# A change to a kernel

A Trainium2 kernel in Tile for eight cores. Each change is traced through the code before it is run; then its result is given, and at the end why.

## The inputs

From the reference program:

~~~python
D_MODEL = 1024
BATCH = 1
SEQ = 512
DEPTH = 2
CHUNK = 64
Q_BLOCK = 128
N_A_LAYERS = DEPTH // 2
N_B_LAYERS = DEPTH - N_A_LAYERS
CONV_WIDTH = 31
D_FF = 4 * D_MODEL
N_HEADS = 8
QK_NOPE_DIM = 128
QK_ROPE_DIM = 64
QK_HEAD_DIM = QK_NOPE_DIM + QK_ROPE_DIM
V_HEAD_DIM = 128
Q_LORA_RANK = 384
KV_LORA_RANK = 256
ROPE_BASE = 10000.0
RMS_EPS = 1e-6
LN_EPS = 1e-5
kernel_name = "yoco_conformer_conv_mla_hybrid"
_drawn_inputs = setup_float32
def setup_float32(seed: int = 0) -> dict:
    key = jax.random.key(0)
    ks = jax.random.split(key, 40)
    f32 = jnp.float32
    def nrm(k, shape, fan_in):
        return jax.random.normal(k, shape, f32) * (fan_in ** -0.5)
    def gain(k, shape):
        return 1.0 + 0.1 * jax.random.normal(k, shape, f32)
    def bias(k, shape):
        return 0.02 * jax.random.normal(k, shape, f32)
    D = D_MODEL
    return {
        "x": jax.random.normal(ks[0], (BATCH, SEQ, D), f32),
        "mix_pre_g": gain(ks[1], (DEPTH, D)),
        "mix_post_g": gain(ks[2], (DEPTH, D)),
        "ffn_pre_g": gain(ks[3], (DEPTH, D)),
        "ffn_post_g": gain(ks[4], (DEPTH, D)),
        "w_ff1": nrm(ks[5], (DEPTH, D, D_FF), D),
        "w_ff2": nrm(ks[6], (DEPTH, D_FF, D), D_FF),
        "conv_w_pw1": nrm(ks[7], (N_A_LAYERS, D, 2 * D), D),
        "conv_b_pw1": bias(ks[8], (N_A_LAYERS, 2 * D)),
        "conv_w_dw": nrm(ks[9], (N_A_LAYERS, CONV_WIDTH, D), CONV_WIDTH),
        "conv_b_dw": bias(ks[10], (N_A_LAYERS, D)),
        "conv_ln_g": gain(ks[11], (N_A_LAYERS, D)),
        "conv_ln_b": bias(ks[12], (N_A_LAYERS, D)),
        "conv_w_pw2": nrm(ks[13], (N_A_LAYERS, D, D), D),
        "conv_b_pw2": bias(ks[14], (N_A_LAYERS, D)),
        "mla_w_dq": nrm(ks[15], (N_B_LAYERS, D, Q_LORA_RANK), D),
        "mla_q_norm_g": gain(ks[16], (N_B_LAYERS, Q_LORA_RANK)),
        "mla_w_uq": nrm(ks[17], (N_B_LAYERS, Q_LORA_RANK, N_HEADS * QK_HEAD_DIM), Q_LORA_RANK),
        "mla_w_o": nrm(ks[18], (N_B_LAYERS, N_HEADS * V_HEAD_DIM, D), N_HEADS * V_HEAD_DIM),
        "kv_in_g": gain(ks[19], (D,)),
        "kv_w_dkv": nrm(ks[20], (D, KV_LORA_RANK), D),
        "kv_norm_g": gain(ks[21], (KV_LORA_RANK,)),
        "kv_w_kr": nrm(ks[22], (D, QK_ROPE_DIM), D),
        "kv_w_uk": nrm(ks[23], (KV_LORA_RANK, N_HEADS * QK_NOPE_DIM), KV_LORA_RANK),
        "kv_w_uv": nrm(ks[24], (KV_LORA_RANK, N_HEADS * V_HEAD_DIM), KV_LORA_RANK),
    }
def setup_float32(seed=0):
    import zlib
    import numpy as np
    out = dict(_drawn_inputs(seed))
    spreads = {}
    factors = {'conv_b_pw1': 2.948, 'conv_ln_b': 2.856, 'mla_q_norm_g': 3.893}
    for name, (base, spread) in spreads.items():
        noise = np.random.default_rng([zlib.crc32(name.encode()), seed]).standard_normal(out[name].shape)
        drawn = base * np.exp(spread * noise) if base else spread * noise
        out[name] = __import__('jax').numpy.asarray(drawn.astype(out[name].dtype))
    for name, factor in factors.items():
        out[name] = (out[name] * factor).astype(out[name].dtype)
    return out
def setup_inputs():
    return {k: jnp.asarray(v).astype(jnp.bfloat16) for k, v in setup_float32(0).items()}
~~~

## The kernel

This version passes the check below. Parts that the changes do not touch are left out, as marked.

~~~python
import numpy as np
import ml_dtypes
from concourse import mybir, bass
from concourse.libnrt import PhysicalAddress, get_dma_mask_from_physical, logical_to_physical_core_id
BF = mybir.dt.bfloat16
F32 = mybir.dt.float32
AF = mybir.ActivationFunctionType
OP = mybir.AluOpType
GRP = [list(range(8))]
ALL8 = ("core_a", "core_b", "hbm")
NARM = 128
RMS_EPS = 1e-6
LN_EPS = 1e-5
def input_shard_spec():
    return {
        "w_ff1": (None, None, "hbm"),
        "w_ff2": (None, "hbm", None),
        "conv_w_dw": (None, None, ALL8),
        "conv_b_dw": (None, ALL8),
        "mla_w_uq": (None, None, "hbm"),
        "mla_w_o": (None, "hbm", None),
        "kv_w_uk": (None, "hbm"),
        "kv_w_uv": (None, "hbm"),
    }
# ... lines 25 to 31 left out
        pa = PhysicalAddress.from_phys(ph, node_id=node)
        out.append((r, ph, pa.rid, pa.pnc, get_dma_mask_from_physical(arm.pa.phys, ph)))
    return rank, out
def eight(m):
    bits = [e for e in range(16) if m >> e & 1]
    return sum(1 << e for e in bits[-8:])
C_C, C_S, C_SEL, C_CT, C_ST, C_MR, C_QI = 0, 64, 128, 192, 320, 448, 960
C_PM = 1088
C_W = 1090
def core_tables():
# ... lines 42 to 44 left out
    C = np.concatenate([cos, cos], 1)
    S = np.concatenate([-sin, sin], 1)
# ... lines 47 to 65 left out
def kernel(tc, ins, outs):
    nc = tc.nc
    V, A, G, T = nc.vector, nc.scalar, nc.gpsimd, nc.tensor
# ... lines 69 to 71 left out
    with tc.manual_schedule(), tc.sbuf_pool(name="sb", bufs=1) as pool, tc.sbuf_pool(name="wts", bufs=4) as wp, \
            tc.psum_pool(name="ps", bufs=8) as pp:
        def bank():
            return pp.tile([128, 512], F32, name="bk", tag="bk")
        def tbank():
            return pp.tile([128, 8, 128], BF, name="bk", tag="bk")
        def t8():
            return pool.tile([128, 4096], BF, name="t8", tag="t8", bufs=2)[:]
        def small(name, w=1):
            return pool.tile([128, w], F32, name=name)
        ex_u = pool.tile([128, 8, 128], BF, name="ex_u")
        ex_f = [[pool.tile([128, 512], BF, name=f"ex_f{l}{h}") for h in range(2)] for l in range(2)]
        ex_o = [pool.tile([128, 512], BF, name=f"ex_o{h}") for h in range(2)]
        ex_l = pool.tile([128, 3, 8, 64], BF, name="ex_l")
        ex_h = [pool.tile([128, 3, 512], BF, name=f"ex_h{h}") for h in range(2)]
        scr_w = pool.tile([128, 512], BF, name="scr_w")
        V.memset(scr_w[:], 1.0)
        for h in range(2):
            V.memset(ex_h[h][:], 0.0)
        def warm(n, w=512, b=None):
            wb = bank() if b is None else b
            for _ in range(n):
                T.matmul(wb[:, 0:w], scr_w[:, 0:128], scr_w[:, 0:w], start=True, stop=True)
# ... lines 95 to 97 left out
        def after(i, f):
            tc.add_manual_dep(i.ins, f.ins.name,
                              mybir.DependencyInfo(mybir.DependencyClass.Sync, mybir.DependencyReason.DATA), reason="order")
        def hold(f):
            held.append(f)
        def load(dst, src, depth=4):
            i = nc.sync.dma_start(out=dst, in_=src)
            while held:
                after(i, held.pop())
            if len(chain) >= depth:
                tc.add_manual_dep(i.ins, chain[-depth].name,
                                  mybir.DependencyInfo(mybir.DependencyClass.Sync, mybir.DependencyReason.DATA),
                                  reason="queue depth")
            chain.append(i.ins)
        def tiny(dst, src):
            nc.sync.dma_start(out=dst, in_=src)
        ident = pool.tile([128, 128], BF, name="ident")
        xt = t8().rearrange("p (t d) -> p t d", t=4)
        RA_MP = 0
        R_MP, R_FP, R_KV, R_LG, R_LB, R_QN, R_KN = 0, 8, 24, 32, 40, 48, 51
        vecsA = pool.tile([8, 128], BF, name="vecsA")
        vecs1 = pool.tile([3, 128], BF, name="vecs1")
        vecsT = pool.tile([31, 128], BF, name="vecsT")
        vecsB = pool.tile([53, 128], BF, name="vecsB")
        nc.sync.dma_start(out=xt[:, 0, :], in_=x[0, 0:128, :])
        A.dma_start(out=vecsA[:], in_=ins["mix_pre_g"][0].rearrange("(k c) -> k c", c=128))
        A.dma_start(out=ident[:], in_=ident_d[:, :])
        A.dma_start(out=vecsT[:], in_=ins["conv_w_dw"][0])
# ... lines 126 to 129 left out
        G.dma_start(out=vecs1[0:2, :],
                    in_=ins["conv_b_pw1"][0].rearrange("(s c) -> s c", s=2)[:, bass.ds(gpid * 128, 128)])
        wpw1 = pool.tile([128, 2048], BF, name="t4", tag="t4", bufs=1)[:].rearrange("p (k c) -> p k c", k=8)
# ... lines 133 to 135 left out
        tab = pool.tile([128, C_W], BF, name="tab")
        x_own = pool.tile([128, 1024], BF, name="x_own")
        bpw2 = pool.tile([1, 1024], BF, name="bpw2")
        wpw2 = [wp.tile([128, 4, 1024], BF, name="w2", tag="w2") for _ in range(2)]
# ... lines 140 to 146 left out
        gbr = pool.tile([128, 1024], BF, name="gbr")
# ... lines 148 to 152 left out
        tiny(bpw2[:], ins["conv_b_pw2"][:, :])
        gb = {}
        def load_gb(name, src):
            gb[name] = pool.tile([128, 1024], BF, name="gb", tag="gb", bufs=2)
            load(gb[name][:], src.partition_broadcast(128))
        load_gb("mpost0", ins["mix_post_g"][0])
        w1c, w2c = [[], []], [[], []]
        def load_w1(l, c):
            w = wp.tile([128, 8, 512], BF, name="w1", tag="w1")
            src = ins["w_ff1"][l, :, c * 512:(c + 1) * 512].rearrange("(k p) c -> p k c", p=128)
            for k in range(0, 8, 2):
                load(w[:, k:k + 2, :], src[:, k:k + 2, :])
            w1c[l].append(w)
        def load_w2(l, c, k0=0, k1=4):
            if k0 == 0:
                w2c[l].append(wp.tile([128, 4, 1024], BF, name="w2", tag="w2"))
            src = ins["w_ff2"][l, c * 512:(c + 1) * 512, :].rearrange("(k p) c -> p k c", p=128)
            for k in range(k0, k1):
                load(w2c[l][c][:, k, :], src[:, k, :])
        load_w1(0, 0)
        with tc.collective(replica_groups=GRP, shared_outs=shared, sems=10) as cc:
            def pair_send(sends):
                for arm in tc.SwitchCoreId([mybir.EngineType.Pool], n=NARM):
                    rank, ps = peers(arm)
                    r, ph, rid, pnc, m = ps[rank ^ 1]
                    for dst, src, sem in sends:
                        cc.remote_dma(dst[:], src[:], remote_sem=sem, pid=pnc, routing_id=rid, dma_engine_mask=m)
                for dst, src, sem in sends:
                    cc.wait_inc(sem, 16, acquire=[dst[:]])
            mh = small("mh")
            V.memset(mh[:], -0.5)
            ones = pool.tile([128, 128], BF, name="ones")
            V.memset(ones[:], 1.0)
            onesD = pool.tile([128, 128], BF, name="onesD")
            V.memset(onesD[:], 1.0 / 1024)
            up = pool.tile([128, 544], BF, name="up")
            V.memset(up[:, 0:32], 0.0)
            scr = pool.tile([128, 1024], BF, name="scr")
            scr2 = pool.tile([128, 1024], BF, name="scr2")
            def rsq(dst, src, scale, eps, w=1):
                tmp = pool.tile([128, w], F32, name="rsqt", tag="rsqt", bufs=4)
                V.tensor_scalar(tmp[:], src, scale, eps, OP.mult, OP.add)
                G.tensor_tensor(dst, tmp[:], mh[:], OP.pow)
            ident32 = pool.tile([128, 32], BF, name="ident32")
# ... lines 197 to 204 left out
            tapb = pool.tile([128, 31], BF, name="tapb")
            diag = pool.tile([128, 31, 32], BF, name="diag")
# ... lines 207 to 210 left out
            us = pool.tile([128, 8, 128], BF, name="us")
            crs = [pool.tile([128, 512], BF, name=f"crs{r}") for r in range(4)]
            xb = {}
            def xtrans(t):
                bs = xb[t] = [tbank()] if t < 3 else [tbank(), tbank()]
                for k in (range(8) if t < 3 else (4, 5, 6, 7, 0, 1, 2, 3)):
                    T.transpose(bs[k // 4 % len(bs)][:, k, :], xt[:, t, k * 128:(k + 1) * 128], ident[:])
            def gain_evac(t, k0, k1, b):
                V.tensor_tensor(xT[:, k0:k1, t * 128:(t + 1) * 128], b[:, k0:k1, :],
                                vA[:, RA_MP + k0:RA_MP + k1].unsqueeze(2).broadcast_to([128, k1 - k0, 128]), OP.mult)
            def xsq(t):
                A.activation(scr[:], xt[:, t, :], AF.Square, accum_out=ssq[:, t:t + 1])
            def xrs(t):
                rsq(rs[:, t:t + 1], ssq[:, t:t + 1], 1.0 / 1024, RMS_EPS)
            rdg = pool.tile([128, 4, 128], BF, name="rdg")
            def rdiag(t):
                V.tensor_scalar(rdg[:, t, :], ident[:], rs[:, t:t + 1], None, OP.mult)
            Rb = pool.tile([128, 512], F32, name="Rb")
            def rrow(hf):
                b = bank()
                for t in (2 * hf, 2 * hf + 1):
                    T.matmul(b[:, (t % 2) * 128:(t % 2 + 1) * 128], ones[:], rdg[:, t, :], start=True, stop=True)
                A.activation(Rb[:, hf * 256:hf * 256 + 256], b[:, 0:256], AF.Copy)
            pb1 = {}
            def pw1(hf, s):
                b = pb1[hf, s] = bank()
                for k in range(8):
                    T.matmul(b[:, 0:256], wpw1[:, k, s * 128:(s + 1) * 128], xT[:, k, hf * 256:hf * 256 + 256],
                             start=(k == 0), stop=(k == 7))
            ths = {}
            def glu_gate(hf):
                th = ths[hf] = pool.tile([128, 256], F32, name="th", tag="th", bufs=2)
                V.tensor_tensor(th[:], pb1[hf, 1][:, 0:256], Rb[:, hf * 256:hf * 256 + 256], OP.mult)
            def glu_sig(hf):
                A.activation(ths[hf][:], ths[hf][:], AF.Tanh, bias=bgH[:], scale=0.5)
                V.tensor_scalar(ths[hf][:], ths[hf][:], 0.5, 0.5, OP.mult, OP.add)
            def glu_out(hf):
                at = pool.tile([128, 256], F32, name="at", tag="at", bufs=2)
                V.tensor_tensor(at[:], pb1[hf, 0][:, 0:256], Rb[:, hf * 256:hf * 256 + 256], OP.mult)
                V.scalar_tensor_tensor(up[:, 30 + hf * 256:286 + hf * 256], at[:], v1[:, 0:1], ths[hf][:],
                                       OP.add, OP.mult)
# ... lines 252 to 263 left out
            def conv_evac():
                for r in range(4):
                    if r % 2 == 0:
                        V.tensor_copy(crs[r][:], cr[r][:])
                    else:
                        A.activation(crs[r][:], cr[r][:], AF.Copy)
            def conv_out():
                fins = [bank(), bank()]
                for r in range(4):
                    for hf in range(2):
                        T.matmul(fins[hf][32 * r:32 * r + 32, 0:256], ident32[:], crs[r][:, hf * 256:hf * 256 + 256],
                                 start=True, stop=True, skip_group_check=True, tile_position=(0, 32 * r))
                for hf in range(2):
                    o_ = us[:, 4 * hf:4 * hf + 4, :].rearrange("p (j d) t -> p j d t", d=2)
                    i_ = fins[hf][:, 0:256].rearrange("p (j t) -> p j t", j=2).unsqueeze(2).broadcast_to([128, 2, 2, 128])
                    if hf == 0:
                        hold(V.tensor_scalar(o_, i_, v1[:, 2:3], None, OP.add))
                    else:
                        A.activation(o_, i_, AF.Identity, bias=v1[:, 2:3])
# ... lines 283 to 338 left out
            dgg = pool.tile([128, 8, 128], BF, name="dgg")
            for k in range(8):
                V.tensor_scalar(dgg[:, k, :], ident[:], vH[:, k:k + 1], None, OP.mult)
            conv_evac()
            warm(4)
            conv_out()
            cc.remote_dma_broadcast_einops(ex_u[:], us[:], remote_sem=cc.sems[0], rearrange="R p S f -> S p R f")
            for c in range(1, 4):
                load_w1(0, c)
            for c in range(2):
                load_w2(0, c)
            mr2 = pool.tile([128, 2], BF, name="mr2")
            mrow = pool.tile([128, 128], BF, name="mrow")
            V.memset(mrow[:], 0.0)
            m = [bank(), bank()]
            for h in range(2):
# ... lines 355 to 359 left out
            sq = pool.tile([128, 8, 128], BF, name="sq")
# ... lines 361 to 365 left out
            for k in range(8):
                T.matmul(e2_p[:, 0:1], sq[:, k, :], onesD[:, 0:1], start=(k == 0), stop=(k == 7))
            lst = small("lst", 6)
            V.tensor_copy(lst[:, 0:1], mean_p[:, 0:1])
            V.tensor_scalar(lst[:, 1:2], lst[:, 0:1], lst[:, 0:1], -1.0, OP.mult, OP.mult)
            V.tensor_scalar(lst[:, 1:2], lst[:, 1:2], LN_EPS, None, OP.add)
            V.tensor_scalar(lst[:, 2:3], e2_p[:, 0:1], lst[:, 1:2], LN_EPS, OP.add, OP.max)
            G.tensor_tensor(lst[:, 3:4], lst[:, 2:3], mh[:], OP.pow)
            dgl = pool.tile([128, 128], BF, name="dg", tag="dg", bufs=2)
            V.tensor_scalar(dgl[:], ident[:], lst[:, 3:4], None, OP.mult)
            V.tensor_tensor(mr2[:, 1:2], lst[:, 3:4], lst[:, 0:1], OP.mult)
            rl_p, mr_p = bank(), bank()
            warm(4)
            T.matmul(rl_p[:, 0:128], ones[:], dgl[:], start=True, stop=True)
            T.matmul(mr_p[0:2, 0:128], mr2[:], ident[:], start=True, stop=True)
            rln = pool.tile([128, 128], BF, name="rln")
            V.tensor_copy(rln[:], rl_p[:, 0:128])
            A.activation(mrow[0:2, :], mr_p[0:2, 0:128], AF.Copy)
            warm(2)
            yn = pool.tile([128, 8, 128], BF, name="yn")
            sl = pool.tile([128, 8, 128], BF, name="sl")
            tn = pool.tile([128, 8, 128], BF, name="tn")
# ... lines 388 to 391 left out
            for g2 in range(2):
                ks_ = slice(g2 * 4, g2 * 4 + 4)
                for k in range(g2 * 4, g2 * 4 + 4):
                    o_ = zps[g2][:, (k % 4) * 128:(k % 4 + 1) * 128]
                    T.matmul(o_, dgg[:, k, :], yn[:, k, :], start=True, stop=False)
                    T.matmul(o_, gbr[:, k * 128:(k + 1) * 128], mrow[:], start=False, stop=True)
                A.activation(tn[:, ks_].rearrange("p k c -> p (k c)"), zps[g2][:], AF.Tanh)
                V.scalar_tensor_tensor(sl[:, ks_].rearrange("p k c -> p (k c)"), tn[:, ks_].rearrange("p k c -> p (k c)"), 1.0,
                                       zps[g2][:], OP.add, OP.mult)
            warm(1)
            for h in range(2):
                for k in range(8):
                    T.matmul(m[h][:], sl[:, k, :], wpw2[k // 4][:, k % 4, h * 512:(h + 1) * 512], start=False, stop=(k == 7))
            wdq = pool.tile([128, 8, 384], BF, name="wdq")
            wuq = pool.tile([128, 3, 768], BF, name="wuq")
            wuv = pool.tile([128, 2, 512], BF, name="wuv")
# ... lines 408 to 426 left out
            uqr = pool.tile([128, 3, 4, 64], BF, name="uqr")
            uqs = pool.tile([128, 3, 4, 64], BF, name="uqs")
            ukT = pool.tile([128, 4, 256], BF, name="ukT")
            class Post:
                def __init__(self, name, m, h_in, g, e2):
                    self.name, self.m, self.h_in, self.g, self.e2 = name, m, h_in, g, e2
                    self.st = small(name + "s", 8)
                    self.mg = pool.tile([128, 1024], BF, name="mg", tag="mg", bufs=2)
                    self.hT = None
                    self.n = 0
                def pieces(self, ids):
                    for i in ids:
                        b, c0, w = self.m[i]
                        A.activation(scr[:, c0:c0 + w], b, AF.Square, accum_out=self.st[:, i:i + 1])
                    for i in ids:
                        b, c0, w = self.m[i]
                        self.acc(i)
                        V.tensor_tensor(self.mg[:, c0:c0 + w], b, gb[self.g][:, c0:c0 + w], OP.mult)
                def acc(self, i):
                    st = self.st
                    V.tensor_scalar(st[:, 4 + self.n:5 + self.n], st[:, i:i + 1], 1.0 / 1024,
                                    self.e2 if self.n == 0 else st[:, 3 + self.n:4 + self.n], OP.mult, OP.add)
                    self.n += 1
                    if self.n == len(self.m):
                        G.tensor_tensor(st[:, 3:4], st[:, 3 + self.n:4 + self.n], mh[:], OP.pow)
                def base(self):
                    self.hT = [bank(), bank()]
                    for k in range(8):
                        T.matmul(self.hT[k // 4][:, (k % 4) * 128:(k % 4 + 1) * 128], self.h_in[:, k * 128:(k + 1) * 128], ident[:],
                                 start=(k % 4 == 0), stop=False, skip_group_check=True)
                def trans(self):
                    dg = pool.tile([128, 128], BF, name="dg", tag="dg", bufs=2)
                    V.tensor_scalar(dg[:], ident[:], self.st[:, 3:4], None, OP.mult)
                    for k in (4, 5, 6, 7, 0, 1, 2, 3):
                        T.matmul(self.hT[k // 4][:, (k % 4) * 128:(k % 4 + 1) * 128], self.mg[:, k * 128:(k + 1) * 128], dg[:],
                                 start=False, stop=True, skip_group_check=True)
                def evac(self, name, row, engs):
                    hT = pool.tile([128, 8, 128], BF, name="hT", tag="hT", bufs=2)
                    for i in range(2):
                        if row is None:
                            o_ = hT[:, i * 4:i * 4 + 4, :].rearrange("p k c -> p (k c)")
                            if engs[i] == "V":
                                V.tensor_copy(o_, self.hT[i][:])
                            else:
                                A.activation(o_, self.hT[i][:], AF.Copy)
                        elif engs[i] == "V":
                            V.tensor_tensor(hT[:, i * 4:i * 4 + 4, :], self.hT[i][:].rearrange("p (k c) -> p k c", k=4),
                                            vT[:, row + i * 4:row + i * 4 + 4].unsqueeze(2).broadcast_to([128, 4, 128]), OP.mult)
                        else:
                            for k in range(i * 4, i * 4 + 4):
                                A.activation(hT[:, k, :], self.hT[i][:, (k % 4) * 128:(k % 4 + 1) * 128], AF.Copy,
                                             scale=vT[:, row + k:row + k + 1])
                    return hT
                def new_h(self):
                    hn = pool.tile([128, 1024], BF, name="hn", tag="hn", bufs=3)
                    for h in range(2):
                        ss = slice(h * 512, h * 512 + 512)
                        V.scalar_tensor_tensor(hn[:, ss], self.mg[:, ss], self.st[:, 3:4], self.h_in[:, ss], OP.mult, OP.add)
                    self.h = hn
                    return hn
                def stat(self, name):
                    st = small(name, 3)
                    for h in range(2):
                        A.activation(scr[:, h * 512:h * 512 + 512], self.h[:, h * 512:h * 512 + 512], AF.Square,
                                     accum_out=st[:, (0, 2)[h]:(1, 3)[h]])
                    V.tensor_scalar(st[:, 1:2], st[:, 0:1], 1.0 / 1024, RMS_EPS, OP.mult, OP.add)
                    V.tensor_scalar(st[:, 1:2], st[:, 2:3], 1.0 / 1024, st[:, 1:2], OP.mult, OP.add)
                    return st
            def evac_out(ps, engs="VA"):
                sb = pool.tile([128, 512], BF, name="sb", tag="sb", bufs=3)
                w = 512 // len(ps)
                for i, b in enumerate(ps):
                    if engs[i] == "V":
                        f = V.tensor_copy(sb[:, i * w:i * w + w], b)
                    else:
                        f = A.activation(sb[:, i * w:i * w + w], b, AF.Copy)
                return sb, f
            def pair_add(ps, ex):
                w = 512 // len(ps)
                for i, b in enumerate(ps):
                    T.matmul(b, ident[:], ex[:, i * w:i * w + w], start=False, stop=True, skip_group_check=True)
            def out_banks():
                bs = [bank(), bank(), bank()]
                pa = [bs[0][:]]
                pb = [bs[1][:, 0:256], bs[2][:, 0:256]]
                return pa, pb, [(bs[0][:], 0, 512), (bs[1][:, 0:256], 512, 256), (bs[2][:, 0:256], 768, 256)]
            def ffn(l, P0, hT, sems):
                h = P0.new_h()
                st = P0.stat(f"fst{l}")
                e2 = small(f"e2{l}")
                V.tensor_scalar(e2[:], st[:, 1:2], st[:, 1:2], RMS_EPS, OP.mult, OP.mult)
                r = pool.tile([128, 16, 128], BF, name="r", tag="r")
                for c in range(4):
                    b = bank()
                    for jj in range(4):
                        for k in (4, 5, 6, 7, 0, 1, 2, 3):
                            T.matmul(b[:, jj * 128:(jj + 1) * 128], w1c[l][c][:, k, jj * 128:(jj + 1) * 128], hT[:, k, :],
                                     start=(k == 4), stop=(k == 3))
                    rr = pool.tile([128, 512], F32, name="rr", tag="rr", bufs=2)
                    A.activation(rr[:], b[:], AF.Relu)
                    V.tensor_tensor(r[:, c * 4:c * 4 + 4, :].rearrange("p k c -> p (k c)"), rr[:], rr[:], OP.mult)
                pa, pb, pieces = out_banks()
                P1 = Post(f"pf{l}", pieces, h, f"fpost{l}", e2[:])
                for j in range(16):
                    T.matmul(pa[0], r[:, j, :], w2c[l][j // 4][:, j % 4, 0:512], start=(j == 0), stop=(j == 15))
                sa, _ = evac_out(pa)
                if l == 0:
                    for k in range(8):
                        V.tensor_scalar(wkv[:, k, :], wkv[:, k, :], vT[:, R_KV + k:R_KV + k + 1], None, OP.mult)
                        V.tensor_scalar(wdq[:, k, :], wdq[:, k, :], vT[:, R_MP + k:R_MP + k + 1], None, OP.mult)
                for j in range(16):
                    for i in range(2):
                        T.matmul(pb[i], r[:, j, :], w2c[l][j // 4][:, j % 4, 512 + i * 256:768 + i * 256],
                                 start=(j == 0), stop=(j == 15))
                sb, f = evac_out(pb)
                pair_send([(ex_f[l][0], sa, cc.sems[sems]), (ex_f[l][1], sb, cc.sems[sems + 1])])
                if l == 0:
                    hold(f)
                    for k in range(4):
                        load(wo[:, k], osrc[:, k])
                    load_gb("mpost1", ins["mix_post_g"][1])
                    load_w1(1, 0)
                    load_w1(1, 1)
                    P1.base()
                pair_add(pa, ex_f[l][0])
                P1.pieces([0])
                if l == 0:
                    for k in range(3):
                        G.tensor_copy(uqs[:, k, :, 0:32], wq4[:, k, :, 160:192])
                        G.tensor_copy(uqs[:, k, :, 32:64], wq4[:, k, :, 128:160])
                        A.activation(uqr[:, k], wq4[:, k, :, 128:192], AF.Copy)
                    tb = tbank()
                    for hh in range(4):
                        for k in range(2):
                            T.transpose(tb[:, hh * 2 + k, :], wuk[:, k, hh * 128:(hh + 1) * 128], ident[:])
                    warm(3)
                pair_add(pb, ex_f[l][1])
                P1.pieces([1, 2])
                if l == 0:
                    A.activation(ukT[:].rearrange("p h c -> p (h c)"), tb[:].rearrange("p k c -> p (k c)"), AF.Copy)
                    warm(6)
                return P1
            eps0 = RMS_EPS
            P0 = Post("p0", [(m[0][:], 0, 512), (m[1][:], 512, 512)], x_own, "mpost0", eps0)
            P0.base()
            P0.pieces([0])
            P0.pieces([1])
            warm(5)
            P0.trans()
            warm(2)
            hT = P0.evac("hT0", R_FP, "VA")
            P1 = ffn(0, P0, hT, 1)
            P1.trans()
            warm(2)
            hkv = hq = P1.evac("hkv", None, "VA")
            KO = (4, 5, 6, 7, 0, 1, 2, 3)
            kv, qsm, cq, lt, qn, qr = (bank() for _ in range(6))
# ... lines 584 to 590 left out
            for k in KO:
                T.matmul(qsm[:, 0:1], hsq[:, k, :], onesD[:, 0:1], start=(k == 4), stop=(k == 3))
            for j in range(3):
                for k in range(8):
                    T.matmul(cq[:, j * 128:(j + 1) * 128], wdq[:, k, j * 128:(j + 1) * 128], hq[:, k, :], start=(k == 0), stop=(k == 7))
            ks = small("ks", 6)
            q_ = ks[:, 0:1]
            ckv = pool.tile([128, 384], BF, name="ckv")
            krt = small("krt", 128)
            A.activation(scr2[:, 0:256], kv[:, 0:256], AF.Square, accum_out=ks[:, 2:3])
            V.tensor_scalar(q_, qsm[:, 0:1], RMS_EPS, None, OP.add)
            V.tensor_scalar(ks[:, 3:4], q_, RMS_EPS, None, OP.mult)
            V.tensor_scalar(ks[:, 1:2], ks[:, 2:3], 1.0 / 256, ks[:, 3:4], OP.mult, OP.add)
            G.tensor_tensor(ks[:, 5:6], q_, mh[:], OP.pow)
            G.tensor_tensor(ks[:, 4:5], ks[:, 1:2], mh[:], OP.pow)
            A.activation(ckv[:, 0:256], kv[:, 0:256], AF.Copy)
            V.tensor_tensor(krt[:, 0:64], kv[:, 256:320], tab[:, C_C:C_C + 64], OP.mult)
            V.tensor_tensor(krt[:, 64:96], kv[:, 288:320], tab[:, C_S:C_S + 32], OP.mult)
            V.tensor_tensor(krt[:, 96:128], kv[:, 256:288], tab[:, C_S + 32:C_S + 64], OP.mult)
            V.tensor_tensor(ckv[:, 256:384].rearrange("p (d c) -> p d c", d=2),
                            krt[:, 0:64].unsqueeze(1).broadcast_to([128, 2, 64]),
                            krt[:, 64:128].unsqueeze(1).broadcast_to([128, 2, 64]), OP.add)
            sel2 = pool.tile([128, 2, 64], BF, name="sel2")
            for i in (1, 0):
                V.tensor_scalar(sel2[:, i, :], tab[:, C_SEL:C_SEL + 64], ks[:, 4 + i:5 + i], None, OP.mult)
            for k in (2, 0, 1):
                T.matmul(lt[:, k * 64:(k + 1) * 64], ckv[:, k * 128:(k + 1) * 128], sel2[:, k // 2, :], start=True, stop=True)
            lsrc = pool.tile([128, 3, 64], BF, name="lsrc")
            for k in range(2):
                V.tensor_scalar(lsrc[:, k, :], lt[:, k * 64:(k + 1) * 64], vT[:, R_KN + k:R_KN + k + 1], None, OP.mult)
            hold(V.tensor_copy(lsrc[:, 2, :], lt[:, 128:192]))
            cc.remote_dma_broadcast_einops(ex_l[:], lsrc[:], remote_sem=cc.sems[3], repeat="R p k f -> S p k R f")
            load_w1(1, 2)
            load_w1(1, 3)
            load_w2(1, 0)
            load_gb("fpost1", ins["ffn_post_g"][1])
            load_w2(1, 1, 0, 1)
            cqT = pool.tile([128, 3, 128], BF, name="cqT")
            cqs = pool.tile([128, 3, 128], BF, name="cqs")
# ... lines 630 to 644 left out
            qnT = pool.tile([128, 4, 128], BF, name="qnT")
# ... lines 646 to 652 left out
            qlT = pool.tile([128, 4, 2, 128], BF, name="qlT")
            for g2 in range(2):
                for i in range(4):
                    hh, k = g2 * 2 + i // 2, i % 2
                    T.matmul(ql[g2][:, i * 128:(i + 1) * 128], ukT[:, hh, k * 128:(k + 1) * 128], qnT[:, hh, :], start=True, stop=True)
                A.activation(qlT[:, g2 * 2:g2 * 2 + 2].rearrange("p a b c -> p (a b c)"), ql[g2][:], AF.Copy)
            for hh in range(4):
                T.matmul(sc[hh][:], tab[:, C_QI:C_QI + 128], tab[:, C_MR:C_MR + 512], start=True, stop=False)
            qrt = pool.tile([128, 2, 2, 128], F32, name="qrt")
            for i, c0 in enumerate((C_CT, C_ST)):
                V.tensor_tensor(qrt[:, i], qr[:, i * 256:(i + 1) * 256].rearrange("p (r c) -> p r c", r=2),
                                tab[:, c0:c0 + 128].unsqueeze(1).broadcast_to([128, 2, 128]), OP.mult)
            qrT = pool.tile([128, 2, 128], BF, name="qrT")
            V.tensor_tensor(qrT[:], qrt[:, 0], qrt[:, 1], OP.add)
            lat = ex_l[:].rearrange("p k r c -> p k (r c)")
            nmx = small("nmx", 16)
            pv = t8()
            P = pv[:, 0:2048].rearrange("p (h c) -> p h c", h=4)
            PT = pv[:, 2048:4096].rearrange("p (h t c) -> p h t c", h=4, t=4)
            vv = pool.tile([128, 2048], BF, name="t4", tag="t4", bufs=1)[:].rearrange("p (k c) -> p k c", k=4)
            oT = pool.tile([128, 4, 128], BF, name="oT")
            vps = {}
            def score(hh):
                b = sc[hh]
                for k in range(2):
                    T.matmul(b[:], qlT[:, hh, k, :], lat[:, k, :], start=False, stop=False)
                pl = slice((hh % 2) * 64, (hh % 2) * 64 + 64)
                T.matmul(b[:], qrT[pl, hh // 2, :], lat[pl, 2, :], start=False, stop=True)
            def smax(hh):
                b = sc[hh]
                V.tensor_reduce(nmx[:, hh:hh + 1], b[:], mybir.AxisListType.X, OP.max)
                V.tensor_scalar(nmx[:, 4 + hh:5 + hh], nmx[:, hh:hh + 1], qs[:, 3:4], None, OP.mult)
                A.activation(P[:, hh, :], b[:], AF.Exp, bias=nmx[:, 4 + hh:5 + hh], scale=qs[:, 2:3], accum_out=nmx[:, 8 + hh:9 + hh])
            def vproj(t):
                b = vps[t] = bank()
                for k in range(2):
                    T.matmul(b[:], lat[:, k, t * 128:(t + 1) * 128], wuv[:, k, :], start=(k == 0), stop=(k == 1))
            def vevac(t):
                A.activation(vv[:, t, :], vps[t][:], AF.Copy)
            dgs = {}
            def norm(hh):
                V.reciprocal(nmx[:, 12 + hh:13 + hh], nmx[:, 8 + hh:9 + hh])
                dg = dgs[hh] = pool.tile([128, 128], BF, name="dgp", tag="dgp", bufs=4)
                V.tensor_scalar(dg[:], ident[:], nmx[:, 12 + hh:13 + hh], None, OP.mult)
            pts, ob = {}, {}
            def ptmm(hh):
                b = pts[hh] = bank()
                for t in range(4):
                    T.matmul(b[:, t * 128:(t + 1) * 128], P[:, hh, t * 128:(t + 1) * 128], dgs[hh][:], start=True, stop=True)
            def ptev(hh, eng):
                o_ = PT[:, hh].rearrange("p t c -> p (t c)")
                if eng == "V":
                    V.tensor_copy(o_, pts[hh][:])
                else:
                    A.activation(o_, pts[hh][:], AF.Copy)
            def pvmm(hh):
                ob[hh] = bank()
                for t in range(4):
                    T.matmul(ob[hh][:, 0:128], vv[:, t, hh * 128:(hh + 1) * 128], PT[:, hh, t, :],
                             start=(t == 0), stop=(t == 3))
            def pvev(hh, eng):
                src = ob[hh][:, 0:128]
                if eng == "V":
                    V.tensor_copy(oT[:, hh], src)
                else:
                    A.activation(oT[:, hh], src, AF.Copy)
# ... lines 719 to 752 left out
            pvev(3, "A")
            pa, pb, pieces = out_banks()
            P2 = Post("p2", pieces, h1, "mpost1", RMS_EPS)
            for hh in range(4):
                T.matmul(pa[0], oT[:, hh, :], wo[:, hh, 0:512], start=(hh == 0), stop=(hh == 3))
            sa, _ = evac_out(pa, "A")
            for i in range(2):
                for hh in range(4):
                    T.matmul(pb[i], oT[:, hh, :], wo[:, hh, 512 + i * 256:768 + i * 256], start=(hh == 0), stop=(hh == 3))
            sb, f = evac_out(pb, "VV")
            pair_send([(ex_o[0], sa, cc.sems[4]), (ex_o[1], sb, cc.sems[5])])
            hold(f)
            load_w2(1, 1, 1, 4)
            load_w2(1, 2)
            load_w2(1, 3)
            P2.base()
            warm(5)
            pair_add(pa, ex_o[0])
            P2.pieces([0])
            warm(2)
            pair_add(pb, ex_o[1])
            P2.pieces([1, 2])
            warm(6)
            P2.trans()
            warm(2)
            hT = P2.evac("hT1", R_FP + 8, "VA")
            P3 = ffn(1, P2, hT, 6)
            h3 = P3.new_h()
            fsem = (cc.sems[8], cc.sems[9])
            flags = small("flags", 4)
            for arm in tc.SwitchCoreId([mybir.EngineType.Pool], n=NARM):
                rank, ps = peers(arm)
# ... lines 785 to 803 left out
~~~

## The check

Each version is built for the chip and then run in the instruction-level simulator with its race detector on. The run must end, and the outputs must be finite and agree with the reference within bounds. A version can fail by a data race, a semaphore race, a deadlock, NaN or inf, wrong values, a read of memory that it has not written, or a refusal by the build. The simulator fills memory that was never written with NaN and refuses most reads of bytes that still belong to an earlier tile. Tile gives a tile its slot at its first write; tiles of one tag take their slots in the order in which the code first writes them, while other ready work may be reordered; a deadlock over slots is found when the kernel is built.

## Change 1, to the kernel above

~~~diff
--- before.py
+++ after.py
@@ -80,8 +80,8 @@
         def small(name, w=1):
             return pool.tile([128, w], F32, name=name)
         ex_u = pool.tile([128, 8, 128], BF, name="ex_u")
-        ex_f = [[pool.tile([128, 512], BF, name=f"ex_f{l}{h}") for h in range(2)] for l in range(2)]
-        ex_o = [pool.tile([128, 512], BF, name=f"ex_o{h}") for h in range(2)]
+        ex_f = [[pool.tile([128, (768, 256)[h]], BF, name=f"ex_f{l}{h}") for h in range(2)] for l in range(2)]
+        ex_o = [pool.tile([128, (768, 256)[h]], BF, name=f"ex_o{h}") for h in range(2)]
         ex_l = pool.tile([128, 3, 8, 64], BF, name="ex_l")
         ex_h = [pool.tile([128, 3, 512], BF, name=f"ex_h{h}") for h in range(2)]
         scr_w = pool.tile([128, 512], BF, name="scr_w")
@@ -157,12 +157,13 @@
             load(gb[name][:], src.partition_broadcast(128))
         load_gb("mpost0", ins["mix_post_g"][0])
         w1c, w2c = [[], []], [[], []]
-        def load_w1(l, c):
-            w = wp.tile([128, 8, 512], BF, name="w1", tag="w1")
+        def load_w1(l, c, k0=0, k1=8):
+            if k0 == 0:
+                w1c[l].append(wp.tile([128, 8, 512], BF, name="w1", tag="w1"))
+            w = w1c[l][c]
             src = ins["w_ff1"][l, :, c * 512:(c + 1) * 512].rearrange("(k p) c -> p k c", p=128)
-            for k in range(0, 8, 2):
+            for k in range(k0, k1, 2):
                 load(w[:, k:k + 2, :], src[:, k:k + 2, :])
-            w1c[l].append(w)
         def load_w2(l, c, k0=0, k1=4):
             if k0 == 0:
                 w2c[l].append(wp.tile([128, 4, 1024], BF, name="w2", tag="w2"))
@@ -179,6 +180,10 @@
                         cc.remote_dma(dst[:], src[:], remote_sem=sem, pid=pnc, routing_id=rid, dma_engine_mask=m)
                 for dst, src, sem in sends:
                     cc.wait_inc(sem, 16, acquire=[dst[:]])
+            tsw = small("tsw", 2)
+            V.memset(tsw[:], 1.0)
+            def act_set(f):
+                A.activation(tsw[:, 0:1], tsw[:, 1:2], f)
             mh = small("mh")
             V.memset(mh[:], -0.5)
             ones = pool.tile([128, 128], BF, name="ones")
@@ -342,6 +347,7 @@
             conv_evac()
             warm(4)
             conv_out()
+            act_set(AF.Sqrt)
             cc.remote_dma_broadcast_einops(ex_u[:], us[:], remote_sem=cc.sems[0], rearrange="R p S f -> S p R f")
             for c in range(1, 4):
                 load_w1(0, c)
@@ -370,17 +376,19 @@
             V.tensor_scalar(lst[:, 1:2], lst[:, 0:1], lst[:, 0:1], -1.0, OP.mult, OP.mult)
             V.tensor_scalar(lst[:, 1:2], lst[:, 1:2], LN_EPS, None, OP.add)
             V.tensor_scalar(lst[:, 2:3], e2_p[:, 0:1], lst[:, 1:2], LN_EPS, OP.add, OP.max)
-            G.tensor_tensor(lst[:, 3:4], lst[:, 2:3], mh[:], OP.pow)
+            A.activation(lst[:, 3:4], lst[:, 2:3], AF.Sqrt)
+            act_set(AF.Tanh)
             dgl = pool.tile([128, 128], BF, name="dg", tag="dg", bufs=2)
-            V.tensor_scalar(dgl[:], ident[:], lst[:, 3:4], None, OP.mult)
-            V.tensor_tensor(mr2[:, 1:2], lst[:, 3:4], lst[:, 0:1], OP.mult)
+            V.reciprocal(lst[:, 4:5], lst[:, 3:4])
+            V.tensor_scalar(dgl[:], ident[:], lst[:, 4:5], None, OP.mult)
+            V.tensor_tensor(mr2[:, 1:2], lst[:, 0:1], lst[:, 4:5], OP.mult)
             rl_p, mr_p = bank(), bank()
             warm(4)
             T.matmul(rl_p[:, 0:128], ones[:], dgl[:], start=True, stop=True)
             T.matmul(mr_p[0:2, 0:128], mr2[:], ident[:], start=True, stop=True)
             rln = pool.tile([128, 128], BF, name="rln")
             V.tensor_copy(rln[:], rl_p[:, 0:128])
-            A.activation(mrow[0:2, :], mr_p[0:2, 0:128], AF.Copy)
+            V.tensor_copy(mrow[0:2, :], mr_p[0:2, 0:128])
             warm(2)
             yn = pool.tile([128, 8, 128], BF, name="yn")
             sl = pool.tile([128, 8, 128], BF, name="sl")
@@ -399,6 +407,7 @@
                 V.scalar_tensor_tensor(sl[:, ks_].rearrange("p k c -> p (k c)"), tn[:, ks_].rearrange("p k c -> p (k c)"), 1.0,
                                        zps[g2][:], OP.add, OP.mult)
             warm(1)
+            act_set(AF.Sqrt)
             for h in range(2):
                 for k in range(8):
                     T.matmul(m[h][:], sl[:, k, :], wpw2[k // 4][:, k % 4, h * 512:(h + 1) * 512], start=False, stop=(k == 7))
@@ -433,22 +442,16 @@
                     self.st = small(name + "s", 8)
                     self.mg = pool.tile([128, 1024], BF, name="mg", tag="mg", bufs=2)
                     self.hT = None
-                    self.n = 0
-                def pieces(self, ids):
-                    for i in ids:
-                        b, c0, w = self.m[i]
-                        A.activation(scr[:, c0:c0 + w], b, AF.Square, accum_out=self.st[:, i:i + 1])
-                    for i in ids:
-                        b, c0, w = self.m[i]
-                        self.acc(i)
-                        V.tensor_tensor(self.mg[:, c0:c0 + w], b, gb[self.g][:, c0:c0 + w], OP.mult)
-                def acc(self, i):
+                def piece(self, i):
+                    b, c0, w = self.m[i]
                     st = self.st
-                    V.tensor_scalar(st[:, 4 + self.n:5 + self.n], st[:, i:i + 1], 1.0 / 1024,
-                                    self.e2 if self.n == 0 else st[:, 3 + self.n:4 + self.n], OP.mult, OP.add)
-                    self.n += 1
-                    if self.n == len(self.m):
-                        G.tensor_tensor(st[:, 3:4], st[:, 3 + self.n:4 + self.n], mh[:], OP.pow)
+                    A.activation(scr[:, c0:c0 + w], b, AF.Square, accum_out=st[:, i:i + 1])
+                    if i < len(self.m) - 1:
+                        V.tensor_scalar(st[:, 4 + i:5 + i], st[:, i:i + 1], 1.0 / 1024, self.e2 if i == 0 else st[:, 3 + i:4 + i],
+                                        OP.mult, OP.add)
+                    else:
+                        A.activation(st[:, 3:4], st[:, i:i + 1], AF.Sqrt, bias=st[:, 3 + i:4 + i], scale=1.0 / 1024)
+                    V.tensor_tensor(self.mg[:, c0:c0 + w], b, gb[self.g][:, c0:c0 + w], OP.mult)
                 def base(self):
                     self.hT = [bank(), bank()]
                     for k in range(8):
@@ -456,7 +459,8 @@
                                  start=(k % 4 == 0), stop=False, skip_group_check=True)
                 def trans(self):
                     dg = pool.tile([128, 128], BF, name="dg", tag="dg", bufs=2)
-                    V.tensor_scalar(dg[:], ident[:], self.st[:, 3:4], None, OP.mult)
+                    V.reciprocal(self.st[:, 7:8], self.st[:, 3:4])
+                    V.tensor_scalar(dg[:], ident[:], self.st[:, 7:8], None, OP.mult)
                     for k in (4, 5, 6, 7, 0, 1, 2, 3):
                         T.matmul(self.hT[k // 4][:, (k % 4) * 128:(k % 4 + 1) * 128], self.mg[:, k * 128:(k + 1) * 128], dg[:],
                                  start=False, stop=True, skip_group_check=True)
@@ -481,7 +485,7 @@
                     hn = pool.tile([128, 1024], BF, name="hn", tag="hn", bufs=3)
                     for h in range(2):
                         ss = slice(h * 512, h * 512 + 512)
-                        V.scalar_tensor_tensor(hn[:, ss], self.mg[:, ss], self.st[:, 3:4], self.h_in[:, ss], OP.mult, OP.add)
+                        V.scalar_tensor_tensor(hn[:, ss], self.mg[:, ss], self.st[:, 7:8], self.h_in[:, ss], OP.mult, OP.add)
                     self.h = hn
                     return hn
                 def stat(self, name):
@@ -492,23 +496,25 @@
                     V.tensor_scalar(st[:, 1:2], st[:, 0:1], 1.0 / 1024, RMS_EPS, OP.mult, OP.add)
                     V.tensor_scalar(st[:, 1:2], st[:, 2:3], 1.0 / 1024, st[:, 1:2], OP.mult, OP.add)
                     return st
-            def evac_out(ps, engs="VA"):
-                sb = pool.tile([128, 512], BF, name="sb", tag="sb", bufs=3)
-                w = 512 // len(ps)
-                for i, b in enumerate(ps):
-                    if engs[i] == "V":
-                        f = V.tensor_copy(sb[:, i * w:i * w + w], b)
+            def evac_out(ps, engs):
+                sb = pool.tile([128, sum(w for _, w in ps)], BF, name=f"sb{len(ps)}", tag=f"sb{len(ps)}", bufs=2)
+                o = 0
+                for (b, w), e in zip(ps, engs):
+                    if e == "V":
+                        f = V.tensor_copy(sb[:, o:o + w], b)
                     else:
-                        f = A.activation(sb[:, i * w:i * w + w], b, AF.Copy)
+                        f = A.activation(sb[:, o:o + w], b, AF.Copy)
+                    o += w
                 return sb, f
             def pair_add(ps, ex):
-                w = 512 // len(ps)
-                for i, b in enumerate(ps):
-                    T.matmul(b, ident[:], ex[:, i * w:i * w + w], start=False, stop=True, skip_group_check=True)
+                o = 0
+                for b, w in ps:
+                    T.matmul(b, ident[:], ex[:, o:o + w], start=False, stop=True, skip_group_check=True)
+                    o += w
             def out_banks():
                 bs = [bank(), bank(), bank()]
-                pa = [bs[0][:]]
-                pb = [bs[1][:, 0:256], bs[2][:, 0:256]]
+                pa = [(bs[0][:], 512), (bs[1][:, 0:256], 256)]
+                pb = [(bs[2][:, 0:256], 256)]
                 return pa, pb, [(bs[0][:], 0, 512), (bs[1][:, 0:256], 512, 256), (bs[2][:, 0:256], 768, 256)]
             def ffn(l, P0, hT, sems):
                 h = P0.new_h()
@@ -528,17 +534,16 @@
                 pa, pb, pieces = out_banks()
                 P1 = Post(f"pf{l}", pieces, h, f"fpost{l}", e2[:])
                 for j in range(16):
-                    T.matmul(pa[0], r[:, j, :], w2c[l][j // 4][:, j % 4, 0:512], start=(j == 0), stop=(j == 15))
-                sa, _ = evac_out(pa)
+                    T.matmul(pa[0][0], r[:, j, :], w2c[l][j // 4][:, j % 4, 0:512], start=(j == 0), stop=(j == 15))
+                    T.matmul(pa[1][0], r[:, j, :], w2c[l][j // 4][:, j % 4, 512:768], start=(j == 0), stop=(j == 15))
+                sa, _ = evac_out(pa, "VA")
                 if l == 0:
                     for k in range(8):
                         V.tensor_scalar(wkv[:, k, :], wkv[:, k, :], vT[:, R_KV + k:R_KV + k + 1], None, OP.mult)
                         V.tensor_scalar(wdq[:, k, :], wdq[:, k, :], vT[:, R_MP + k:R_MP + k + 1], None, OP.mult)
                 for j in range(16):
-                    for i in range(2):
-                        T.matmul(pb[i], r[:, j, :], w2c[l][j // 4][:, j % 4, 512 + i * 256:768 + i * 256],
-                                 start=(j == 0), stop=(j == 15))
-                sb, f = evac_out(pb)
+                    T.matmul(pb[0][0], r[:, j, :], w2c[l][j // 4][:, j % 4, 768:1024], start=(j == 0), stop=(j == 15))
+                sb, f = evac_out(pb, "A")
                 pair_send([(ex_f[l][0], sa, cc.sems[sems]), (ex_f[l][1], sb, cc.sems[sems + 1])])
                 if l == 0:
                     hold(f)
@@ -546,10 +551,11 @@
                         load(wo[:, k], osrc[:, k])
                     load_gb("mpost1", ins["mix_post_g"][1])
                     load_w1(1, 0)
-                    load_w1(1, 1)
+                    load_w1(1, 1, 0, 4)
                     P1.base()
                 pair_add(pa, ex_f[l][0])
-                P1.pieces([0])
+                P1.piece(0)
+                P1.piece(1)
                 if l == 0:
                     for k in range(3):
                         G.tensor_copy(uqs[:, k, :, 0:32], wq4[:, k, :, 160:192])
@@ -561,17 +567,17 @@
                             T.transpose(tb[:, hh * 2 + k, :], wuk[:, k, hh * 128:(hh + 1) * 128], ident[:])
                     warm(3)
                 pair_add(pb, ex_f[l][1])
-                P1.pieces([1, 2])
+                P1.piece(2)
                 if l == 0:
                     A.activation(ukT[:].rearrange("p h c -> p (h c)"), tb[:].rearrange("p k c -> p (k c)"), AF.Copy)
-                    warm(6)
+                    warm(3)
                 return P1
             eps0 = RMS_EPS
             P0 = Post("p0", [(m[0][:], 0, 512), (m[1][:], 512, 512)], x_own, "mpost0", eps0)
             P0.base()
-            P0.pieces([0])
-            P0.pieces([1])
-            warm(5)
+            P0.piece(0)
+            P0.piece(1)
+            warm(3)
             P0.trans()
             warm(2)
             hT = P0.evac("hT0", R_FP, "VA")
@@ -593,16 +599,15 @@
             for j in range(3):
                 for k in range(8):
                     T.matmul(cq[:, j * 128:(j + 1) * 128], wdq[:, k, j * 128:(j + 1) * 128], hq[:, k, :], start=(k == 0), stop=(k == 7))
-            ks = small("ks", 6)
+            ks = small("ks", 8)
             q_ = ks[:, 0:1]
             ckv = pool.tile([128, 384], BF, name="ckv")
             krt = small("krt", 128)
             A.activation(scr2[:, 0:256], kv[:, 0:256], AF.Square, accum_out=ks[:, 2:3])
+            V.tensor_scalar(ks[:, 3:4], qsm[:, 0:1], RMS_EPS, RMS_EPS, OP.add, OP.mult)
             V.tensor_scalar(q_, qsm[:, 0:1], RMS_EPS, None, OP.add)
-            V.tensor_scalar(ks[:, 3:4], q_, RMS_EPS, None, OP.mult)
-            V.tensor_scalar(ks[:, 1:2], ks[:, 2:3], 1.0 / 256, ks[:, 3:4], OP.mult, OP.add)
-            G.tensor_tensor(ks[:, 5:6], q_, mh[:], OP.pow)
-            G.tensor_tensor(ks[:, 4:5], ks[:, 1:2], mh[:], OP.pow)
+            A.activation(ks[:, 4:5], ks[:, 2:3], AF.Sqrt, bias=ks[:, 3:4], scale=1.0 / 256)
+            A.activation(ks[:, 5:6], q_, AF.Sqrt)
             A.activation(ckv[:, 0:256], kv[:, 0:256], AF.Copy)
             V.tensor_tensor(krt[:, 0:64], kv[:, 256:320], tab[:, C_C:C_C + 64], OP.mult)
             V.tensor_tensor(krt[:, 64:96], kv[:, 288:320], tab[:, C_S:C_S + 32], OP.mult)
@@ -612,7 +617,8 @@
                             krt[:, 64:128].unsqueeze(1).broadcast_to([128, 2, 64]), OP.add)
             sel2 = pool.tile([128, 2, 64], BF, name="sel2")
             for i in (1, 0):
-                V.tensor_scalar(sel2[:, i, :], tab[:, C_SEL:C_SEL + 64], ks[:, 4 + i:5 + i], None, OP.mult)
+                V.reciprocal(ks[:, 6 + i:7 + i], ks[:, 4 + i:5 + i])
+                V.tensor_scalar(sel2[:, i, :], tab[:, C_SEL:C_SEL + 64], ks[:, 6 + i:7 + i], None, OP.mult)
             for k in (2, 0, 1):
                 T.matmul(lt[:, k * 64:(k + 1) * 64], ckv[:, k * 128:(k + 1) * 128], sel2[:, k // 2, :], start=True, stop=True)
             lsrc = pool.tile([128, 3, 64], BF, name="lsrc")
@@ -620,6 +626,7 @@
                 V.tensor_scalar(lsrc[:, k, :], lt[:, k * 64:(k + 1) * 64], vT[:, R_KN + k:R_KN + k + 1], None, OP.mult)
             hold(V.tensor_copy(lsrc[:, 2, :], lt[:, 128:192]))
             cc.remote_dma_broadcast_einops(ex_l[:], lsrc[:], remote_sem=cc.sems[3], repeat="R p k f -> S p k R f")
+            load_w1(1, 1, 4, 8)
             load_w1(1, 2)
             load_w1(1, 3)
             load_w2(1, 0)
@@ -658,6 +665,7 @@
                 A.activation(qlT[:, g2 * 2:g2 * 2 + 2].rearrange("p a b c -> p (a b c)"), ql[g2][:], AF.Copy)
             for hh in range(4):
                 T.matmul(sc[hh][:], tab[:, C_QI:C_QI + 128], tab[:, C_MR:C_MR + 512], start=True, stop=False)
+            act_set(AF.Exp)
             qrt = pool.tile([128, 2, 2, 128], F32, name="qrt")
             for i, c0 in enumerate((C_CT, C_ST)):
                 V.tensor_tensor(qrt[:, i], qr[:, i * 256:(i + 1) * 256].rearrange("p (r c) -> p r c", r=2),
@@ -754,12 +762,13 @@
             pa, pb, pieces = out_banks()
             P2 = Post("p2", pieces, h1, "mpost1", RMS_EPS)
             for hh in range(4):
-                T.matmul(pa[0], oT[:, hh, :], wo[:, hh, 0:512], start=(hh == 0), stop=(hh == 3))
-            sa, _ = evac_out(pa, "A")
-            for i in range(2):
-                for hh in range(4):
-                    T.matmul(pb[i], oT[:, hh, :], wo[:, hh, 512 + i * 256:768 + i * 256], start=(hh == 0), stop=(hh == 3))
-            sb, f = evac_out(pb, "VV")
+                T.matmul(pa[0][0], oT[:, hh, :], wo[:, hh, 0:512], start=(hh == 0), stop=(hh == 3))
+                T.matmul(pa[1][0], oT[:, hh, :], wo[:, hh, 512:768], start=(hh == 0), stop=(hh == 3))
+            sa, _ = evac_out(pa, "VA")
+            for hh in range(4):
+                T.matmul(pb[0][0], oT[:, hh, :], wo[:, hh, 768:1024], start=(hh == 0), stop=(hh == 3))
+            sb, f = evac_out(pb, "A")
+            act_set(AF.Sqrt)
             pair_send([(ex_o[0], sa, cc.sems[4]), (ex_o[1], sb, cc.sems[5])])
             hold(f)
             load_w2(1, 1, 1, 4)
@@ -768,11 +777,12 @@
             P2.base()
             warm(5)
             pair_add(pa, ex_o[0])
-            P2.pieces([0])
+            P2.piece(0)
+            P2.piece(1)
             warm(2)
             pair_add(pb, ex_o[1])
-            P2.pieces([1, 2])
-            warm(6)
+            P2.piece(2)
+            warm(3)
             P2.trans()
             warm(2)
             hT = P2.evac("hT1", R_FP + 8, "VA")
~~~

### Trace

1. The diff in order.
 - `ex_f`, `ex_o`: halves become 768 and 256 columns instead of 512 and 512.
 - `load_w1` takes `k0, k1`. The tile is appended to `w1c[l]` at `k0 == 0`, and tag `w1` keeps 4 slots.
 - `tsw` and `act_set` are new: a one-column ScalarE activation.
 - `act_set(AF.Sqrt)` is added after `conv_out`.
 - The layer-norm block uses Sqrt on ScalarE plus a VectorE reciprocal into `lst[:, 4:5]`; the `mrow` copy moves to VectorE.
 - `act_set(AF.Sqrt)` is added after the tanh block.
 - `Post.pieces/acc` becomes `piece`, so `st[:, 3:4]` now holds a square root. `trans` writes a reciprocal into `st[:, 7:8]`, and `new_h` reads `st[:, 7:8]`.
 - `evac_out`, `pair_add`, `out_banks`: (AP, width) pairs, tags `sb2` and `sb1` with 2 slots each. `pa` covers banks 0 and 1, `pb` covers bank 2.
 - `ffn`: the loops follow the new split, `load_w1(1, 1, 0, 4)` is shortened, and `piece` and `warm` calls change.
 - `ks` goes to 8 columns, with Sqrt and reciprocal.
 - `load_w1(1, 1, 4, 8)`, `act_set(AF.Exp)` and the output projection with P2 close the diff.

2. Exchange sizes. `sa` has 512 + 256 = 768 columns and goes to `ex_f[l][0]` of 768; `sb` has 256 and goes to `ex_f[l][1]` of 256. The same holds for `ex_o`. In `pair_add`, `pa` reads `ex[:, 0:512]` and `ex[:, 512:768]`; `pb` reads `ex[:, 0:256]`. Column order is 0, 512, 768 in both the sends and the `pieces` triples, so both peers agree. Each send still has its own semaphore, and `wait_inc(sem, 16, acquire=[dst[:]])` is unchanged. Closed.

3. Weight split. `load_w1(1, 1, 0, 4)` appends index 1 after `load_w1(1, 0)` appended index 0, and loads k = 0, 2. `load_w1(1, 1, 4, 8)` takes `w = w1c[1][1]` and loads k = 4, 6. Then (1, 2) and (1, 3) append indices 2 and 3. The full load for l = 0 runs k = 0, 2, 4, 6. All eight planes are written before `ffn(1, ...)` reads them. Slot reuse: (1, 1) takes the slot of (0, 1), whose matmuls are issued before `pair_send` in `ffn(0)`. No cycle is visible.

4. `act_set`. `V.memset(tsw[:], 1.0)` writes both columns, and the activation reads column 1 and writes column 0. All calls are on ScalarE, whose queue the Trainium skill calls strict FIFO. Each call only pre-loads a table; a table load comes before every activation that needs one. Closed.

5. Layer norm. `lst[:, 2:3]` is at least LN_EPS, so Sqrt is positive. `V.reciprocal(lst[:, 4:5], lst[:, 3:4])` fills column 4 of 6, then `dgl` and `mr2[:, 1:2]` read column 4. Both operands are fp32 SBUF. The new `mrow` copy reads PSUM fp32 and writes bf16 to SBUF on VectorE, which is legal; `V.memset(mrow[:], 0.0)` precedes it on the same engine and the tracked dependency orders them. Closed.

6. `piece` by hand. With two pieces (P0): i = 0 gives `st[:, 0:1]` by accumulation, then `st[:, 4:5] = st0/1024 + e2`. For i = 1, Sqrt takes `st[:, 1:2]` with bias `st[:, 4:5]` into `st[:, 3:4]`. With three pieces: `st4 = st0/1024 + e2`, `st5 = st1/1024 + st4`, and i = 2 uses bias `st[:, 5:6]`. Every bias column is written earlier, and `small(name + "s", 8)` holds columns 0 to 7. Closed for column 3.

7. Column 7: who writes it before each `new_h`? The only printed writer is `V.reciprocal(self.st[:, 7:8], self.st[:, 3:4])` inside `trans`. The reader is `self.st[:, 7:8]` in `new_h`, as a pointer scalar.
 - P0: `P0.trans()` runs, then `ffn(0, P0, hT, 1)` calls `P0.new_h()`. Written first.
 - P1 of layer 0: `P1.trans()` runs directly after `ffn(0, ...)`. The line making `h1` is left out, but `trans` is earlier than every left-out line after it.
 - P2: `P2.trans()` runs, then `ffn(1, P2, hT, 6)` calls `P2.new_h()`. Written first.
 - P3: `P3 = ffn(1, P2, hT, 6)` is followed at once by `h3 = P3.new_h()`. There is no `P3.trans()` between them.

8. Does `ffn` itself write P3's column 7? For l = 1 it creates `P1 = Post(f"pf{l}", ...)`, calls `piece(0)`, `piece(1)`, `piece(2)` and returns. `P1.base()` is under `l == 0`. The pieces write columns 0, 1, 2, 4, 5 and 3. `__init__` only declares `st` and clears nothing. `small` names it `pf1s`, distinct from `pf0s`, so no other instance fills it. Column 7 of `pf1s` is therefore unwritten when both halves of `hn` read it. The old code read column 3, which `acc` filled without `trans`; moving the reciprocal into `trans` removed that. Later left-out lines cannot supply the value, since a write traced after the read does not feed it.

9. PSUM split. `pa[0][0]` is bank 0, `pa[1][0]` is bank 1 columns 0:256, and `pb[0][0]` is bank 2. Each starts with `start=(j == 0)` in its own bank, so interleaving groups of `pa` clears no other group's bits. `pair_add` then accumulates with `start=False` on columns already written. The two `pa` copies on VectorE and ScalarE read different banks. Closed.

10. Slots of `sb2`: three users (ffn 0, P2, ffn 1) on 2 slots of 1536 bytes; `sb1` has three users on 2 slots of 512 bytes. The third user needs the first send to be finished reading, and that send precedes a whole attention phase. The growth is 4096 − 3072 = 1024 bytes per partition; the total cannot be formed from the printed lines.

11. `ks`. `ks[:, 3:4] = (qsm + eps) * eps`, as before. Column 4 is Sqrt of `ks2/256 + ks3`, column 5 is Sqrt of `q_`. The loop writes columns 7 then 6 and reads each back; the width of 8 fits. A left-out reader of columns 1, 4 or 5 cannot be ruled out and is not judged.

12. Weighing. The certain fault, on every schedule and every core, is `P3.new_h()` reading `pf1s[:, 7:8]`, which nothing wrote. The simulator holds NaN there, so if the read itself were not reported, NaN would follow in `h3`; the cause and first event is the unwritten read. The remaining places close or stay undecided on left-out lines. The forecast is a failure by reading memory that was never written, with NaN as the second way it might be named.

Verdict before the run: it reads memory that it has not written, or goes out of bounds (chance of passing: 3 in 100).

### Result

The version read memory that it had not written, or went out of bounds.

~~~text
concourse.bass_interp.WorkerFailure: Worker process crashed during simulation: 2 (exit code 1), 7 (exit code 1), 8 (exit code 1)
Worker 2 raised RuntimeError: Attempt to read data for sbuf tensor pf1s_2088 (id: 156) accessed memory that's uninitialized
(The other workers' errors are in this exception's `raised`, and on stderr.)
~~~

## Trying a fix

Steps 7 and 8 found this fault: `pf1s_2088` in the message is the statistics tile of P3, and its column 7 is never written. The reciprocal has to come wherever the last piece is taken, because every instance runs `piece` but P3 never runs `trans`.

~~~diff
--- before.py
+++ after.py
@@ -453,4 +453,6 @@
                         A.activation(st[:, 3:4], st[:, i:i + 1], AF.Sqrt, bias=st[:, 3 + i:4 + i], scale=1.0 / 1024)
                     V.tensor_tensor(self.mg[:, c0:c0 + w], b, gb[self.g][:, c0:c0 + w], OP.mult)
+                    if i == len(self.m) - 1:
+                        V.reciprocal(st[:, 7:8], st[:, 3:4])
                 def base(self):
                     self.hT = [bank(), bank()]
@@ -460,5 +462,4 @@
                 def trans(self):
                     dg = pool.tile([128, 128], BF, name="dg", tag="dg", bufs=2)
-                    V.reciprocal(self.st[:, 7:8], self.st[:, 3:4])
                     V.tensor_scalar(dg[:], ident[:], self.st[:, 7:8], None, OP.mult)
                     for k in (4, 5, 6, 7, 0, 1, 2, 3):
~~~

The last `piece` of P0, P1, P2 and P3 now writes column 7 after the square root in column 3, so `trans` and `new_h` both read a written reciprocal. Neither the tiles nor the number of reciprocals for P0 to P2 changes; P3 gains one. The remaining risk lies in the lines left out after `h3`, which the first run did not finish, and in output values not yet compared. Chance of passing: 90 in 100.

The patched version passed the check.

The run confirms that the version with both hunks passes in the simulator; it was not run on a chip. The patch cures the fault: the value is now supplied. It gives up no printed part of the change. "P3 never runs `trans`" holds for the printed lines before `h3 = P3.new_h()`; for those left out after it, it is a guess. Neither hunk was tested alone.

## Why change 1 failed

The rule that decides the case is the check's own: a version can fail by a read of memory that it has not written. What protected `new_h` before the change was that it read column 3, which `acc` filled from the pieces of each instance, with no call of `trans` needed.

A chip would be harmed too (not run): the code supplies no inverse norm, so in `hn` the term `self.mg` would be scaled by whatever SBUF held there.

The trace in hindsight. The forecast before the first run was right, and steps 7 and 8 decided it. The slot sums of step 10 hold: 4096 − 3072 = 1024 bytes for those tags. Step 11's unseen readers of `ks` rested on left-out lines; the patched version keeps those lines and passes, so that doubt closes for the simulator, as do the slot reuse of steps 3 and 10.

To carry over. When a change moves the computation of a value into one method of a class and makes another method read it, list every instance that calls the reading method and check that the value has been written for it before that call.
